# A change to a kernel

A Trainium2 kernel in raw Bass. Each change is traced through the code before it is run; then its result is given, and at the end why.

## The inputs

From the reference program:

~~~python
D_MODEL = 1024
BATCH = 1
SEQ = 512
DEPTH = 1
DEC_BATCH = 1
DEC_SEQ = 512
PAST_LEN = 128
GRID_W = 64
EPS = 1e-6
SSD_HEAD_DIM = 64
D_INNER = D_MODEL // 2
SSD_HEADS = D_INNER // SSD_HEAD_DIM
SSD_GROUPS = 2
SSD_STATE = 64
SSD_CHUNK = 128
CONV_W = 4
CONV_LEFT = (CONV_W - 1) // 2
CONV_CH = D_INNER + 2 * SSD_GROUPS * SSD_STATE
DT_MIN = 0.001
DT_MAX = 0.1
NA_HEADS = 4
NA_HEAD_DIM = D_MODEL // 16
NA_WIDTH = NA_HEADS * NA_HEAD_DIM
NA_MAX_KH = 8
NA_KW = 16
POOL_WINDOWS = (2, 4, 8, 16)
POOL_GROUPS = 4
POOL_WIDTH = D_MODEL - D_INNER - NA_WIDTH
POOL_GROUP_DIM = POOL_WIDTH // POOL_GROUPS
D_MIX = D_INNER + NA_WIDTH + POOL_WIDTH
D_IN = D_INNER + CONV_CH + 2 * SSD_HEADS + 3 * NA_WIDTH + POOL_WIDTH
SPLIT_POINTS = (D_INNER, D_INNER + CONV_CH, D_INNER + CONV_CH + 2 * SSD_HEADS, D_INNER + CONV_CH + 2 * SSD_HEADS + NA_WIDTH, D_INNER + CONV_CH + 2 * SSD_HEADS + 2 * NA_WIDTH, D_INNER + CONV_CH + 2 * SSD_HEADS + 3 * NA_WIDTH)
N_MEM = 256
~~~

The reference program's inputs, by name, type and shape:

~~~text
x_prompt: float32 [1, 512, 1024]
x_sample: float32 [1, 512, 1024]
mem_prompt: float32 [1, 256, 1024]
mem_sample: float32 [1, 256, 1024]
norm_mix: float32 [1, 1024]
w_in: float32 [1, 1024, 2320]
conv_w: float32 [1, 4, 768]
conv_b: float32 [1, 768]
dt_bias: float32 [1, 2, 8]
a_log: float32 [1, 2, 8]
d_skip: float32 [1, 8]
ssd_norm: float32 [1, 512]
na_q_norm: float32 [1, 64]
na_k_norm: float32 [1, 64]
na_rpb: float32 [1, 4, 15, 31]
pool_w: float32 [1, 4, 64, 64]
pool_scale: float32 [1, 256]
w_out: float32 [1, 1024, 1024]
norm_xa: float32 [1, 1024]
norm_mem: float32 [1, 1024]
w_xq: float32 [1, 1024, 512]
w_xkv: float32 [1, 1024, 1024]
xq_norm: float32 [1, 128]
xk_norm: float32 [1, 128]
w_xo: float32 [1, 512, 1024]
norm_ffn: float32 [1, 1024]
w_router_group: float32 [1, 1024, 4]
b_router_group: float32 [1, 4]
w_router_expert: float32 [1, 1024, 32]
b_router_expert: float32 [1, 32]
w_e_gate: float32 [1, 32, 1024, 256]
w_e_up: float32 [1, 32, 1024, 256]
w_e_down: float32 [1, 32, 256, 1024]
~~~

## The kernel

This version passes the check below. Parts that the changes do not touch are left out, as marked.

~~~python
from contextlib import ExitStack
import concourse.bass as bass
import numpy as np
from concourse import mybir
F32 = mybir.dt.float32
F32R = mybir.dt.float32r
F16 = mybir.dt.float16
BF16 = mybir.dt.bfloat16
I32 = mybir.dt.int32
U32 = mybir.dt.uint32
ALU = mybir.AluOpType
ACT = mybir.ActivationFunctionType
AX_X = mybir.AxisListType.X
P = 128
D = 1024
KT = D // P
SEQS = 2
T = 512
TPS = T // P
NT = SEQS * TPS
EPS = 1e-6
NEG = -1e30
SSD_H, SSD_P, SSD_G, SSD_N = 8, 64, 2, 64
D_INNER = SSD_H * SSD_P
CONV_W = 4
GRID_W, ROWS = 64, 8
NA_H, NA_D, NA_KW = 4, 64, 16
RPB_R, RPB_C = 15, 31
POOL_D = 64
OFF_Z, OFF_XBC, OFF_DT = 0, 512, 1280
OFF_Q, OFF_V, OFF_U = 1296, 1808, 2064
N_MEM, XA_H, XA_D = 256, 4, 128
NG, EPG, NE = 4, 8, 32
DE = 256
NO = (2 * NT * P - 1) // P
NL = 8 + NE
U_QK, U_V, U_BCU, U_XS, U_Z = range(5)
U_MK, U_MV, U_OUT0, U_OUT1, U_XQ, U_XO = range(10, 16)
N_RAW = 2
LIMIT = 229344
N_BANKS = 8
N_FIRST = 2
N_CONST = 8
N_INIT = 8
N_RPOOL = 5
ROUND = 2.0 ** 23
def timeline():
    tl = []
    def mixed(main, *others):
        for group in spread(main, *others):
            tl.extend(group)
    def spread(main, *others):
        n, out = len(main), []
        for i, step in enumerate(main):
            out.append(list(step if isinstance(step, list) else [step]))
            for o in others:
                for x in o[len(o) * i // n:len(o) * (i + 1) // n]:
                    out[-1] += x if isinstance(x, list) else [x]
        return out
    def quarters(u):
        return [("w", u, q) for q in range(4)]
# ... lines 62 to 78 left out
        z, norm, h_t = [("z", "z", i) for i in tiles], [("norm", st, i) for i in nxt], [("hT", st, i) for i in nxt]
# ... lines 80 to 96 left out
    for i in range(-2, NT + 2):
        def on(j, *steps):
            return list(steps) if 0 <= j < NT else []
# ... lines 100 to 105 left out
        tl += on(i, ("xav", i))
        tl += on(i + 1, ("xs1", i + 1))
        tl += on(i + 2, ("hn1", "xq", i + 2), ("hn2", "xq", i + 2))
        tl += on(i - 2, ("rank", i - 2), ("slots", i - 2))
        if i == -1:
            tl.append(("norm", "xa", 2))
        if i < 0:
            tl += quarters(U_XO)[2 * i + 4:2 * i + 6]
        tl += on(i - 1, ("norm", "ffn", i - 1))
        tl += on(i, ("xo", i))
        tl += on(i - 1, ("hT", "ffn", i - 1), ("router", i - 1))
    return tl + [("place",)]
def lagged(st, tiles):
    out = []
    for i in tiles:
        out.append([("hn1", st, i)] + ([("hn3", st, i - 1)] if i > tiles[0] else []) + [("hn2", st, i)])
    return out + [[("hn3", st, tiles[-1])]]
def ssd_groups(s):
    dec, y, out = ([(kind, s, c) for c in range(TPS)] for kind in ("sdec", "sy", "sout"))
    back = [[("sback", s, 1), dec[0]]]
    return back + [[y[0]], [dec[1], out[0]], [y[1]], [dec[2], out[1]], [y[2]], [dec[3], out[2]], [y[3]], [out[3]]]
def bank_uses(step):
    kind = step[0]
# ... lines 129 to 157 left out
UNIT_OF = {"qk": U_QK, "z": U_Z, "mk": U_MK, "mv": U_MV, "xq": U_XQ}
class Plan:
    def __init__(self):
        self.tl = timeline()
        self.place = {}
        self.nth = {}
# ... lines 164 to 193 left out
        kind = step[0]
# ... lines 195 to 210 left out
    def unit_last(self, u):
        if u < 10:
            s, k = divmod(u, 5)
            t = s * TPS + TPS - 1
            return {U_QK: ("hn1", "qk", t), U_V: ("vc", s, 1), U_BCU: ("u", s, 1), U_XS: ("conv", s, 3),
                    U_Z: ("z", "z", t)}[k]
        return {U_MK: ("hn1", "mk", 3), U_MV: ("mv", "mv", 3), U_OUT0: ("out", "out", NT - 1, 0),
                U_OUT1: ("out", "out", NT - 1, 1), U_XQ: ("hn1", "xq", NT - 1), U_XO: ("xo", NT - 1)}[u]
    def ht_last(self, use):
        st, i = use[1], use[2]
        return {"mix": ("z", "z", i), "mem": ("mv", "mv", i), "out": ("out", "out", i, 1), "xa": ("hn1", "xq", i)}[st]
def encoder_layer(nc, dram, out):
    plan = Plan()
    TL = plan.tl
    ctx = ExitStack()
    with ctx:
        def sem(name):
            return ctx.enter_context(nc.semaphore(name))
        psum = ExitStack()
        bank = [psum.enter_context(nc.psum_tensor(f"bank{b}", [P, 512], F32)) for b in range(N_BANKS)]
        psum.close()
        xg_ps = ctx.enter_context(nc.psum_tensor("xg_ps", [P, 1024], F32))
        gu_ps = [ctx.enter_context(nc.psum_tensor(f"gu_ps{i}", [P, 512], F32)) for i in range(2)]
        hb_ps = ctx.enter_context(nc.psum_tensor("hb_ps", [P, 512], F32))
        r_ps = ctx.enter_context(nc.psum_tensor("r_ps", [P, 512], F32))
        y_ps = ctx.enter_context(nc.psum_tensor("y_ps", [P, 1024], F32))
        mix_dram = nc.dram_tensor("mix_scratch", (NT, P, KT, P), F32).ap()
        z_dram = nc.dram_tensor("gate_scratch", (NT, P, D_INNER), F32).ap()
        hn_dram = nc.dram_tensor("ffn_rows", (NT * P, D), F32).ap()
        px_dram = nc.dram_tensor("partial_rows", (NT * P, D), F32).ap()
# ... lines 241 to 243 left out
        def sb(name, shape, dt=F32):
            t = stk.enter_context(nc.sbuf_tensor(name, shape, dt))
            at[name] = nc.sbuf_base - int(np.prod(shape[1:])) * 4
            return t
        x_sb = sb("x_sb", [P, NT, D])
# ... lines 249 to 252 left out
        def carve(*shape):
            n = int(np.prod(shape))
            v = xfree[:, taken[0]:taken[0] + n]
            taken[0] += n
            assert taken[0] <= NT * D
            if len(shape) == 2:
                v = v.rearrange("p (a b) -> p a b", a=shape[0])
            elif len(shape) == 3:
                v = v.rearrange("p (a b c) -> p a b c", a=shape[0], b=shape[1])
            return v
# ... lines 263 to 308 left out
        def sm(name, shape, dt=F32):
            return mix_stack.enter_context(nc.sbuf_tensor(name, shape, dt))
# ... lines 311 to 378 left out
        NORMED = {"mix": (xn, gain), "mem": (xn, gain), "xa": (xn, gain), "ffn": (xn_ffn, gain_ffn)}
        def se(name, shape, base, off=0, dt=F32):
            return nc.alloc_sbuf_tensor_at(name, shape, dt, offset=at[base] + off)
# ... lines 382 to 384 left out
        N_EW = len(places)
        eraw = [se(f"eraw{i}", [P, 2048], b, o) for i, (b, o) in enumerate(places)]
        elo = [se(f"elo{i}", [P, 2048], b, o, F32R) for i, (b, o) in enumerate(places)]
        ghi = [se(f"ghi{i}", [P, 2, 4, DE], "x_sb", 2 * K4 * i, F32R) for i in range(3)]
# ... lines 389 to 391 left out
        xg = [se("xg0", [P, D], "Wl1", 2 * K4), se("xg1", [P, D], "Wl1", 3 * K4), se("xg2", [P, D], "xn", 4 * K4)]
        pg = [se(f"pg{i}", [P, D], "xn", K4 * i) for i in range(4)]
        small = [at["xkT"] + 6 * K4]
        def sw(name, shape, dt=F32):
            t = nc.alloc_sbuf_tensor_at(name, shape, dt, offset=small[0])
            small[0] += -(-int(np.prod(shape[1:])) * 4 // 32) * 32
            assert small[0] <= at["router_b"]
            return t
# ... lines 400 to 433 left out
        csum_done = sem("csum_done")
        slots_done = sem("slots_done")
        ids_done = sem("ids_done")
        g_in = sem("g_in")
        g_exp = sem("g_exp")
        vals_done = sem("vals_done")
        vals_full = sem("vals_full")
        meta_done = sem("meta_done")
        count_done = sem("count_done")
        x_st = sem("x_st")
        eraw_ld = [sem(f"eraw_ld{i}") for i in range(N_EW)]
        ghi_done = sem("ghi_done")
        dhi_done = sem("dhi_done")
        glo_done = sem("glo_done")
        first_low = sem("first_low")
        dlo_v = sem("dlo_v")
        dlo_p = sem("dlo_p")
        g_used = sem("g_used")
        d_used = sem("d_used")
        zeroed = sem("zeroed")
        xg_ld = [sem(f"xg_ld{i}") for i in range(3)]
        pg_ld = [sem(f"pg_ld{i}") for i in range(4)]
        xg_full = sem("xg_full")
        xg_high = sem("xg_high")
# ... lines 458 to 475 left out
        def expert(n):
            return n % NG * EPG + n // NG
        def piece(n, j):
            return (3 * n + j) % N_EW, (3 * n + j) // N_EW
        def fill(n, j):
            k, turn = piece(n, j)
            two = sum(x % 3 < 2 for x in range(k, 3 * n + j + 1, N_EW))
            return eraw_ld[k], 16 * (turn + 1 + two)
        def further(eng, body, first=None):
            eng.wait_ge(count_done, 1)
            count = eng.value_load(ovi[0:1, NO:NO + 1], min_val=0, max_val=NO)
            with eng.If(count > 0):
                if first is not None:
                    first()
                with eng.Fori(0, NO) as b:
                    with eng.If(b < count):
                        body(b)
# ... lines 493 to 499 left out
        xn_done = sem("xn_done")
# ... lines 501 to 548 left out
        def pb(step, j=0):
            return bank[plan.place[step, j] % N_BANKS]
        def wait_full(eng, step, j=0):
            n = plan.place[step, j]
            eng.wait_ge(full[n % N_BANKS], n // N_BANKS + 1)
        def wait_released(eng, step, j=0):
            own = plan.own_release(step, j)
            if own:
                eng.wait_ge(named[own[0]], own[1])
            else:
                n = plan.place[step, j]
                eng.wait_ge(free[n % N_BANKS], plan.free_no[step, j])
        def take(pe, step, j=0):
            n = plan.place[step, j]
            if n >= N_BANKS:
                wait_released(pe, *plan.use_at[n - N_BANKS])
            return bank[n % N_BANKS]
        def is_full(step, j=0):
            return full[plan.place[step, j] % N_BANKS]
        def is_free(step, j=0):
            return free[plan.place[step, j] % N_BANKS]
        def raw_of(step):
            return raw[plan.raw_no[step] % N_RAW]
        def wait_raw(eng, step):
            r = plan.raw_no[step]
            eng.wait_ge(raw_full[r % N_RAW], 32 * (r // N_RAW + 1))
        def ht_cols(step):
            i = plan.ht_no[step] % TPS
            return slice(i * P, (i + 1) * P)
        def unit_w(u):
            return Wh[u % 2], Wl[u % 2]
        def nth(*step):
            return plan.nth[step]
# ... lines 582 to 584 left out
        def softmax_step(s, m):
            return ("xs1", m) if s == 2 else ("na1", s, m)
        def sm_no(s, m):
            return softmaxes.index(softmax_step(s, m))
        def xw_no(s, backward, c):
            return 6 * s + (TPS - 1 - c if backward else TPS - 1 + c)
        def second_step(k):
            x = softmaxes[k]
            return ("xs2", x[1]) if x[0] == "xs1" else ("na2",) + x[1:]
        def prob_banks(x):
            return bank_uses(x)
        def wait_transposed(eng, k):
            if k:
                x = second_step(k - 1)
                for half in range(prob_banks(x)):
                    wait_full(eng, x, half)
        conv_steps = [x for x in TL if x[0] == "conv"]
        uses_u = [x[1:] for x in TL if x[0] == "u"]
        def decayed(pool, s, dr, c, per_head, heads):
            if dr:
                if (s, c) != (0, TPS - 1):
                    prev = ("sback", s, c + 1) if c < TPS - 1 else ("sy", s - 1, TPS - 2)
                    wait_full(pool, prev, 3 if prev[0] == "sy" else 0)
            else:
                prev = ("sy", s, c - 1) if c else ("sback", s, 1)
                wait_full(pool, prev, 3 if prev[0] == "sy" else 0)
            pool.tensor_tensor(heads(xw[:, :]), heads(xs[:, c, :]), per_head(wst[:, dr, c, :], SSD_P), ALU.mult)\
                .then_inc(xw_done, 1)
        def wait_na_pool(eng):
            eng.wait_ge(nao_st[SEQS - 1], 16 * 2)
            eng.wait_ge(po_st[SEQS - 1], 16 * 2)
        def wait_mixed(eng):
            eng.wait_ge(ssd_st[SEQS - 1], 16 * TPS)
            eng.wait_ge(nao_st[SEQS - 1], 16 * 2)
            eng.wait_ge(po_st[SEQS - 1], 16 * 2)
        chunks = [(s, c) for s in range(SEQS) for c in range(TPS)]
        def before(kind, step):
            return sum(x[0] == kind for x in TL[:TL.index(step)])
        HN_GROUPS = {"qk": (8, 64), "mk": (4, 128), "xq": (4, 128)}
        STEP_UNIT = {"qk": U_QK, "z": U_Z}
        def unit_for(st, i):
            if st in STEP_UNIT:
                return 5 * (i // TPS) + STEP_UNIT[st]
            return UNIT_OF[st]
        HT_STAGE = {"qk": "mix", "z": "mix", "mk": "mem", "mv": "mem", "xq": "xa"}
        def col_range(u):
            if u < 10:
                return {U_QK: ("w_in", OFF_Q, 512), U_V: ("w_in", OFF_V, 256), U_XS: ("w_in", OFF_XBC, 512),
                        U_Z: ("w_in", OFF_Z, 512)}[u % 5]
            return {U_MK: ("w_xkv", 0, 512), U_MV: ("w_xkv", 512, 512), U_OUT0: ("w_out", 0, 512),
                    U_OUT1: ("w_out", 512, 512), U_XQ: ("w_xq", 0, 512)}[u]
# ... lines 636 to 638 left out
            def released_raw(r):
                step = plan.raws[r]
                if step[0] == "w":
                    sp.wait_ge(w_low, 1 + nth(*step))
                elif step[0] == "norm":
                    sp.wait_ge(xn_done, 1 + nth(*step))
                else:
                    sp.wait_ge(low, 2 * plan.ht_no[step] + 2)
# ... lines 647 to 729 left out
            def more_first():
                sp.wait_ge(o_v, 1)
                sp.wait_ge(g_used, 2 * NE)
            def more(b):
                e = sp.value_load(ovi[0:1, bass.ds(b, 1)], min_val=0, max_val=NE - 1)
                sp.wait_ge(d_used, b + NE)
                for j in range(3):
                    load_piece(e, j, j, f_ld[j])
            further(sp, more, more_first)
        @block.tensor
        def _(pe):
            def three(dst, ah, al, bh, bl, first, last):
                pe.matmul(dst, ah, bh, start=first, stop=False)
                pe.matmul(dst, ah, bl, start=False, stop=False)
                return pe.matmul(dst, al, bh, start=False, stop=last)
            def wait_ht(st, i):
                step = ("mixT", st, i) if st == "out" else ("hT", st, i)
                pe.wait_ge(low, 2 * plan.ht_no[step] + 2)
                return ht_cols(step)
            def wait_unit(u):
                pe.wait_ge(w_low, 1 + nth("w", u, 3))
            def tokens_by_weights(step, st, i, n=512):
                c = wait_ht(HT_STAGE[st], i)
                u = unit_for(st, i)
                wait_unit(u)
                wh, wl = unit_w(u)
                b = take(pe, step)
                for k in range(KT):
                    last = three(b[:, 0:n], hTh[:, k, c], hTl[:, k, c], wh[:, k * 512:k * 512 + n],
                                 wl[:, k * 512:k * 512 + n], k == 0, k == KT - 1)
                last.then_inc(is_full(step), 1)
            def channels_by_tokens(step, s, u, c0, m=P):
                wait_ht("mix", s * TPS + TPS - 1)
                wait_unit(u)
                wh, wl = unit_w(u)
                b = take(pe, step)
                for k in range(KT):
                    w = slice(k * 512 + c0, k * 512 + c0 + m)
                    last = three(b[0:m, :], wh[:, w], wl[:, w], hTh[:, k, :], hTl[:, k, :], k == 0, k == KT - 1)
                last.then_inc(is_full(step), 1)
            pe.wait_ge(first_ld, 16 * N_FIRST)
            for step in TL:
# ... lines 772 to 1022 left out
                elif kind == "router":
                    i = step[1]
                    pe.wait_ge(router_ld, 64)
                    for half in range(2):
                        wait_released(pe, ("hT", "ffn", i), half)
                    pe.wait_ge(r_pool, N_RPOOL)
                    b = take(pe, step)
# ... lines 1030 to 1049 left out
            def turn_rows(n):
                pe.wait_ge(xg_ld[n % 3], 16 * (n // 3 + 1))
                if n:
                    pe.wait_ge(xg_low, 2 * n)
                for k in range(KT):
                    ins = pe.transpose(xg_ps[:, k * P:(k + 1) * P], xg[n % 3][:, k:D:KT], ident[:, :])
                    if k % 4 == 3:
                        ins.then_inc(xg_full, 1)
            def gate_up(n):
                pe.wait_ge(xg_low, 2 * n + 2)
                if n > 1:
                    pe.wait_ge(hb_done, n - 1)
                for j in range(2):
                    g = 2 * n + j
                    if g:
                        pe.wait_ge(glo_done, g)
                    else:
                        pe.wait_ge(first_low, 1)
                    hi, lo = ghi[g % 3], elo[piece(n, j)[0]][:, :].rearrange("p (a k n) -> p a k n", a=2, k=4)
                    for kk in range(4):
                        k = 4 * j + kk
                        last = three(gu_ps[n % 2][:, :].rearrange("p (a n) -> p a n", a=2), xgH[n % 2][:, k, :],
                                     xgL[n % 2][:, k, :], hi[:, :, kk, :], lo[:, :, kk, :], k == 0, k == KT - 1)
                    last.then_inc(g_used, 1)
            def turn_hidden(n):
                pe.wait_ge(hb_done, n + 1)
                if n:
                    pe.wait_ge(hb_low, n)
                for k in range(2):
                    last = pe.transpose(hb_ps[:, k * P:(k + 1) * P], ehb[:, k:DE:2], ident[:, :])
                last.then_inc(hb_full, 1)
# ... lines 1081 to 1109 left out
            def more_first():
                pe.wait_ge(o_v, 1)
                pe.wait_ge(meta_done, 1)
                for j in range(2 * NT):
                    last = pe.matmul(r_ps[:, 0:4 * (NO + 1)].rearrange("p (a b) -> p a b", a=4), oneh_p[:, j, :],
                                     idv3[:, j, :, :], start=j == 0, stop=j == 2 * NT - 1)
                last.then_inc(o_pe, 1)
                pe.wait_ge(hb_done, NE)
                pe.wait_ge(ey_done, NE)
# ... lines 1119 to 1144 left out
        def _(act):
            chain = [0]
            def link(ins):
                chain[0] += 1
                ins.then_inc(a_chain, 1)
                act.wait_ge(a_chain, chain[0])
            n = [0]
            def load(dst, src):
                act.dma_start(dst, src).then_inc(first_ld if n[0] < N_FIRST else const_ld, 16)
                n[0] += 1
            def row(ap, count, offset=0):
                return bass.AP(ap.tensor, offset, [[0, P], [1, count]])
# ... lines 1157 to 1160 left out
            load(rows[:, :], row(dram["l_rows"], 40))
            load(pw_sb[:, :, :], dram["pool_w"][0].rearrange("(m g) c d -> (g c) m d", g=2))
            load(p_inv[:, :, :], dram["c_inv"])
            load(bias_in[:, :, :, :, :], dram["l_bias_in"])
            load(bias_ed[:, :, :, :, :], dram["l_bias_ed"])
            load(mask, dram["c_mask"])
            assert n[0] == N_FIRST + N_CONST
            def copy(dst, src, **kw):
                return act.activation(dst, src, ACT.Copy, **kw)
            for step in TL:
                kind = step[0]
                if kind == "init":
                    act.wait_ge(const_ld, 16 * N_CONST)
                    act.activation(a_row[:, :], a_row[:, :], ACT.Exp).then_inc(init_a, 1)
                elif kind == "w":
                    u, q = step[1], step[2]
                    wait_raw(act, step)
                    if u >= 2:
                        prev = plan.unit_last(u - 2)
                        wait_full(act, prev, bank_uses(prev) - 1)
                    wh, _wl = unit_w(u)
                    src, dst = raw_of(step), wh
                    if u < 10 and u % 5 == U_V:
                        copy(wh[:, q * 1024:(q + 1) * 1024].rearrange("p (k n) -> p k n", k=2)[:, :, 0:272],
                             src[:, :].rearrange("p (k n) -> p k n", k=2)[:, :, 0:272]).then_inc(w_high, 1)
                    else:
                        copy(wh[:, q * 1024:(q + 1) * 1024], src[:, :]).then_inc(w_high, 1)
                elif kind == "norm":
                    st, i = step[1], step[2]
                    k = nth(*step)
                    if k and not (st == "ffn" and i == 0):
                        wait_full(act, [x for x in transposed if (x[1] == "ffn") == (st == "ffn")
                                        and TL.index(x) < TL.index(step)][-1], 1)
                    if st == "ffn" and i:
# ... lines 1195 to 1197 left out
                        src = raw_of(step)[:, :]
                    else:
                        if st == "xa":
                            act.wait_ge(x1, 1 + max(nth("out", "out", i, half) for half in range(2)))
                        else:
                            act.wait_ge(x2, 2 * i + 2)
                        src = x_sb[:, i, :]
                    act.activation(NORMED[st][0][:, :], src, ACT.Square, accum_out=ssq[:, k:k + 1]).then_inc(sq_done, 1)
                    if st == "ffn":
                        act.dma_start(px_dram[i * P:(i + 1) * P, :], x_sb[:, i, :]).then_inc(x_st, 16)
                elif kind == "hT" and step[1] == "ffn":
                    i = step[2]
                    for half in range(2):
                        wait_full(act, step, half)
                        if i and half == 0:
                            wait_full(act, ("router", i - 1))
                        copy(hf[:, 4 * half:4 * half + 4, :], pb(step, half)[:, :].rearrange("p (a b) -> p a b", a=4))\
                            .then_inc(is_free(step, half), 1)
                elif kind in ("hT", "mixT"):
# ... lines 1217 to 1245 left out
                elif kind == "dtp":
                    wait_full(act, step)
                    if step[1]:
                        act.wait_ge(conv_out, 1 + nth("conv", step[1] - 1, 3))
                    copy(cth[0:16, :], pb(step)[0:16, :]).then_inc(is_free(step), 1)
                elif kind == "dtt":
                    wait_full(act, step)
                    if step[1]:
                        act.wait_ge(dt_v, 4 * step[1])
                    copy(dtr[:, :, :].rearrange("p c h -> p (c h)"), pb(step)[:, 0:64]).then_inc(is_free(step), 1)
                elif kind == "vt":
                    s, m = step[1], step[2]
# ... lines 1258 to 1262 left out
                elif kind == "mv":
                    wait_full(act, step)
                    wait_na_pool(act)
                    copy(xv[:, step[2], :], pb(step)[:, :]).then_inc(is_free(step), 1)
                elif kind == "conv":
                    k = nth(*step)
# ... lines 1269 to 1272 left out
                elif kind == "convT":
                    s, m = step[1], step[2]
                    if m <= 4:
# ... lines 1276 to 1282 left out
                        dst = xs[:, :, m * P:(m + 1) * P] if m < 4 else btm[:, :, :]
                        copy(dst, src).then_inc(is_free(step), 1)
                elif kind == "u":
                    wait_full(act, step)
# ... lines 1287 to 1289 left out
                    else:
                        act.wait_ge(init_p, 2)
                    copy(up[:, 8:T + 8], pb(step)[:, :]).then_inc(is_free(step), 1)
                elif kind == "z":
                    k = nth(*step)
# ... lines 1295 to 1344 left out
                elif kind == "xav":
                    wait_full(act, step)
                    if step[1]:
                        wait_full(act, ("xo", step[1] - 1), 1)
                    copy(oTh[:, :], pb(step)[:, :]).then_inc(o_high, 1)
            def rows_high(n):
                if n > 1:
                    act.wait_ge(g_used, 2 * n - 2)
                for half in range(2):
                    act.wait_ge(xg_full, 2 * n + half + 1)
                    copy(xgH[n % 2][:, 4 * half:4 * half + 4, :],
                         xg_ps[:, half * 512:half * 512 + 512].rearrange("p (a b) -> p a b", a=4)).then_inc(xg_high, 1)
            def gate_high(n, j):
                g = 2 * n + j
                act.wait_ge(*fill(n, j))
                if g > 2:
                    act.wait_ge(g_used, g - 2)
                copy(ghi[g % 3][:, :, :, :].rearrange("p a k n -> p (a k n)"), eraw[piece(n, j)[0]][:, :])\
                    .then_inc(ghi_done, 1)
            def down_high(n):
                act.wait_ge(*fill(n, 2))
                if n > 1:
                    act.wait_ge(d_used, n - 1)
                copy(dhi[n % 2][:, :, :].rearrange("p k n -> p (k n)"), eraw[piece(n, 2)[0]][:, :]).then_inc(dhi_done, 1)
            def hidden_tanh(n):
                act.wait_ge(g_used, 2 * n + 2)
                if n:
                    act.wait_ge(hb_done, n)
                act.activation(eth[:, :], gu_ps[n % 2][:, 0:DE], ACT.Tanh, scale=0.5).then_inc(th_done, 1)
            def hidden_high(n):
                act.wait_ge(hb_full, n + 1)
                if n:
                    act.wait_ge(d_used, n)
                copy(hbH[:, :, :], hb_ps[:, 0:2 * P].rearrange("p (a b) -> p a b", a=2)).then_inc(hb_high, 1)
            act.wait_ge(x_st, 16 * NT)
            act.wait_ge(xn_done, 1 + nth("norm", "ffn", NT - 1))
            gate_high(0, 0)
            gate_high(0, 1)
            down_high(0)
            act.wait_ge(ids_done, 1)
            act.wait_ge(g_in, 1)
            act.activation(r_g[:, :, :], r_g[:, :, :], ACT.Exp)
            act.activation(r_t[:, 1, :], r_t[:, 0, :], ACT.Exp).then_inc(g_exp, 1)
            rows_high(0)
            gate_high(1, 0)
            hidden_tanh(0)
# ... lines 1391 to 1403 left out
            def more_first():
                act.wait_ge(g_used, 2 * NE)
                act.wait_ge(hb_low, NE)
            def more(b):
# ... lines 1408 to 1411 left out
                act.wait_ge(f_ld[2], 16 * b + 16)
                copy(dhi[0][:, :, :].rearrange("p k n -> p (k n)"), eraw[2][:, :]).then_inc(f_a, 1)
                act.wait_ge(f_pe, 3 * b + 1)
                copy(xgH[0][:, :, :].rearrange("p a b -> p (a b)"), xg_ps[:, :]).then_inc(f_a, 1)
                act.wait_ge(f_pe, 3 * b + 2)
                act.activation(eth[:, :], gu_ps[0][:, 0:DE], ACT.Tanh, scale=0.5).then_inc(f_a, 1)
                act.wait_ge(f_pe, 3 * b + 3)
                copy(hbH[:, :, :], hb_ps[:, 0:2 * P].rearrange("p (a b) -> p a b", a=2)).then_inc(f_a, 1)
            further(act, more, more_first)
        @block.vector
        def _(dve):
            chain = [0]
            def link(ins):
                chain[0] += 1
                ins.then_inc(s_chain, 1)
                dve.wait_ge(s_chain, chain[0])
            tt, ts, stt = dve.tensor_tensor, dve.tensor_scalar, dve.scalar_tensor_tensor
            dve.wait_ge(first_ld, 16 * N_FIRST)
            def derive_constants():
                dve.wait_ge(const_ld, 16 * N_CONST)
                dve.tensor_copy(tri_r[:, :, :], tri_in).then_inc(init, 1)
                ts(ones_r[:, :], ident[:, :], 0.0, 1.0, ALU.mult, ALU.add).then_inc(init, 1)
                ts(g_na[:, 0:1], g_na[:, 0:1], NA_D ** -0.5, None, ALU.mult).then_inc(init, 1)
                ts(g_xa[:, 0:1], g_xa[:, 0:1], XA_D ** -0.5, None, ALU.mult).then_inc(init, 1)
                ts(cwh[:, :, :], cw[:, :, :], 0.5, None, ALU.mult).then_inc(init, 1)
                ts(cbh[:, :], cb[:, :], 0.5, None, ALU.mult).then_inc(init, 1)
                tt(bias_in[:, :, :, :, :].rearrange("p a b r c -> p (a b r) c"),
                   bias_in[:, :, :, :, :].rearrange("p a b r c -> p (a b r) c"),
                   mask.unsqueeze(1).to_broadcast([P, 4 * ROWS, 32]), ALU.add).then_inc(init, 1)
                dve.wait_ge(init_a, 1)
                ts(a_row[:, :], a_row[:, :], -1.0, None, ALU.mult).then_inc(init, 1)
                dve.wait_ge(init, N_INIT)
                dve.wait_ge(init_p, 2)
            def per_head(v, n):
                return v.unsqueeze(2).to_broadcast([v.shape[0], v.shape[1], n])
            def heads(v, h):
                return v.rearrange("p (h d) -> p h d", h=h)
            def normalise(step):
                w = 256 if step[0] == "xs1" or step[2] < 3 else P
                if step[0] == "xs1":
                    wait_released(dve, step, 1)
                else:
                    dve.wait_ge(exp_done, 1 + nth(*step))
                link(dve.reciprocal(prs[:, :], psm[:, :]))
                tt(prob[:, :, 0:w], prob[:, :, 0:w], per_head(prs[:, :], w), ALU.mult).then_inc(prob_done, 1)
            for step in TL:
                kind = step[0]
                if kind == "init":
                    derive_constants()
                elif kind == "w":
                    u, q = step[1], step[2]
                    dve.wait_ge(w_high, 1 + nth(*step))
                    wh, wl = unit_w(u)
                    cols = slice(q * 1024, (q + 1) * 1024)
                    src, h, lo = raw_of(step)[:, :], wh[:, cols].bitcast(F32), wl[:, cols]
                    if u < 10 and u % 5 == U_V:
                        src, h, lo = (x.rearrange("p (k n) -> p k n", k=2)[:, :, 0:272] for x in (src, h, lo))
                    tt(lo, src, h, ALU.subtract).then_inc(w_low, 1)
                elif kind == "norm":
                    st, i = step[1], step[2]
# ... lines 1472 to 1476 left out
                    to, g = NORMED[st]
                    stt(to[:, :], src, rs[:, k:k + 1], g[:, :], ALU.mult, ALU.mult).then_inc(xn_done, 1)
                elif kind == "mixT" or kind == "hT" and step[1] != "ffn":
                    k = plan.ht_no[step]
                    c = ht_cols(step)
                    for half in range(2):
# ... lines 1483 to 1485 left out
                        tt(hTl[:, f, c], src.rearrange("p (a b) -> p a b", a=4), hTh[:, f, c].bitcast(F32),
                           ALU.subtract).then_inc(low, 1)
                elif kind == "hn1":
                    k = nth(*step)
# ... lines 1490 to 1561 left out
                elif kind == "dtv":
# ... lines 1563 to 1571 left out
                    link(dve.tensor_copy(laH[:, :, :], la[:, :, :]))
                    tt(laL[:, :, :], la[:, :, :], laH[:, :, :].bitcast(F32), ALU.subtract).then_inc(dt_v, 1)
                elif kind == "dt":
                    k = nth(*step)
# ... lines 1576 to 1726 left out
                elif kind == "xav":
                    dve.wait_ge(o_high, step[1] + 1)
                    tt(oTl[:, :], pb(step)[:, :], oTh[:, :].bitcast(F32), ALU.subtract).then_inc(o_low, 1)
                elif kind == "out":
                    i, half = step[2:]
                    wait_full(dve, step)
                    dve.wait_ge(x_ld[i // TPS], 16 * TPS)
                    r = slice(512 * half, 512 * half + 512)
                    tt(x_sb[:, i, r], x_sb[:, i, r], pb(step)[:, :], ALU.add).then_inc(x1, 1)
                elif kind == "xo":
                    i = step[1]
                    for half in range(2):
                        wait_full(dve, step, half)
                        r = slice(512 * half, 512 * half + 512)
                        tt(x_sb[:, i, r], x_sb[:, i, r], pb(step, half)[:, :], ALU.add).then_inc(x2, 1)
                elif kind == "router":
                    i = step[1]
# ... lines 1744 to 1789 left out
            def over(v, n):
                return v.unsqueeze(2).to_broadcast([P, v.shape[1], n])
            def along(v, n):
                return v.unsqueeze(1).to_broadcast([P, n, v.shape[1]])
            wait_released(dve, ("place",))
            tt(r_g[:, :, :], logits[:, :, 0:NG], gm8[:, :, 0:1].to_broadcast([P, NT, NG]), ALU.subtract)
            tt(r_t[:, 0, :], em8[:, :, 1], em8[:, :, 0], ALU.subtract).then_inc(g_in, 1)
            def rows_low(n):
                for half in range(2):
                    dve.wait_ge(xg_high, 2 * n + half + 1)
                    f = slice(4 * half, 4 * half + 4)
                    tt(xgL[n % 2][:, f, :], xg_ps[:, half * 512:half * 512 + 512].rearrange("p (a b) -> p a b", a=4),
                       xgH[n % 2][:, f, :].bitcast(F32), ALU.subtract).then_inc(xg_low, 1)
            def gate_low(n, j):
                g = 2 * n + j
                k = piece(n, j)[0]
                dve.wait_ge(ghi_done, g + 1)
                tt(elo[k][:, :], eraw[k][:, :], ghi[g % 3][:, :, :, :].rearrange("p a k n -> p (a k n)").bitcast(F32),
                   ALU.subtract).then_inc(glo_done, 1)
            def down_low(n):
                k = piece(n, 2)[0]
                dve.wait_ge(dhi_done, n + 1)
                tt(elo[k][:, 0:D], eraw[k][:, 0:D], dhi[n % 2][:, 0, :].bitcast(F32), ALU.subtract).then_inc(dlo_v, 1)
            def hidden(n):
                dve.wait_ge(th_done, n + 1)
                if n:
                    dve.wait_ge(hb_full, n)
                b = gu_ps[n % 2]
                stt(ehb[:, :], eth[:, :], 1.0, b[:, 0:DE], ALU.add, ALU.mult).then_inc(hb_part, 1)
                dve.wait_ge(hb_part, n + 1)
                tt(ehb[:, :], ehb[:, :], b[:, DE:2 * DE], ALU.mult).then_inc(hb_done, 1)
            def hidden_low(n):
                dve.wait_ge(hb_high, n + 1)
                tt(hbL[:, :, :], hb_ps[:, 0:2 * P].rearrange("p (a b) -> p a b", a=2), hbH[:, :, :].bitcast(F32),
                   ALU.subtract).then_inc(hb_low, 1)
            def add_rows(n):
                e = expert(n)
                dve.wait_ge(d_used, n + 1)
                dve.wait_ge(pg_ld[n % 4], 16 * (n // 4 + 1))
                stt(pg[n % 4][:, :], y_ps[:, :], gate_s[:, e:e + 1], pg[n % 4][:, :], ALU.mult, ALU.add)\
                    .then_inc(ey_done, 1)
# ... lines 1831 to 1850 left out
            def slot_values():
                dve.wait_ge(vals_full, 1)
                link(dve.tensor_copy(r_w[:, :, :].rearrange("p a b -> p (a b)"), r_ps[:, 0:3 * NE]))
                link(tt(gate_s[:, :], r_w[:, 1, :], r_w[:, 2, :], ALU.add))
                stt(idf[:, :], r_w[:, 0, :], 5000.0, hrow[:, :], ALU.mult, ALU.add)
                link(ts(hrow2[:, :], hrow[:, :], float(T), 5000.0, ALU.is_lt, ALU.mult))
                link(stt(hrow2[:, :], hrow2[:, :], 5000.0 - T, hrow[:, :], ALU.add, ALU.add))
                stt(ids[:, :], r_w[:, 0, :], -5000.0, hrow2[:, :], ALU.mult, ALU.add)
                link(ts(hrow3[:, :], hrow[:, :], 5000.0, None, ALU.add))
                stt(idp[:, :], r_w[:, 0, :], -5000.0, hrow3[:, :], ALU.mult, ALU.add).then_inc(meta_done, 1)
            def whole_blocks(dst, src):
                link(ts(dst, src, 1.0 / P, 0.5 / P - 0.5, ALU.mult, ALU.add))
                link(ts(dst, dst, ROUND, None, ALU.add))
                link(ts(dst, dst, ROUND, 0.0, ALU.subtract, ALU.max))
            def counts():
                dve.memset(ov[:, 2, :], 1.0)
                link(ts(n_e[:, :], r_ps[:, 3 * NE:4 * NE], 1.0, None, ALU.subtract))
                whole_blocks(ov[:, 0, :], n_e[:, :])
                link(dve.tensor_tensor_scan(ov[:, 1, :], ov[:, 2, :], ov[:, 0, :], 0.0, ALU.mult, ALU.add))
                link(tt(ov[:, 3, :], ov[:, 1, :], ov[:, 0, :], ALU.subtract))
                dve.tensor_copy(ovi[:, NO:NO + 1], ov[:, 1, NE - 1:NE]).then_inc(count_done, 1)
# ... lines 1872 to 1936 left out
            def more(b):
# ... lines 1938 to 1945 left out
                tt(elo[2][:, :], eraw[2][:, :], dhi[0][:, :, :].rearrange("p k n -> p (k n)").bitcast(F32),
                   ALU.subtract).then_inc(f_v, 1)
                dve.wait_ge(f_a, 4 * b + 2)
                tt(xgL[0][:, :, :].rearrange("p a b -> p (a b)"), xg_ps[:, :],
                   xgH[0][:, :, :].rearrange("p a b -> p (a b)").bitcast(F32), ALU.subtract).then_inc(f_v, 1)
                dve.wait_ge(f_a, 4 * b + 3)
                stt(ehb[:, :], eth[:, :], 1.0, gu_ps[0][:, 0:DE], ALU.add, ALU.mult).then_inc(f_v, 1)
# ... lines 1953 to 1955 left out
                tt(hbL[:, :, :], hb_ps[:, 0:2 * P].rearrange("p (a b) -> p a b", a=2), hbH[:, :, :].bitcast(F32),
                   ALU.subtract).then_inc(f_v, 1)
                dve.wait_ge(d_used, b + NE + 1)
                stt(pg[0][:, :], y_ps[:, :], fgate[:, 0:1], pg[0][:, :], ALU.mult, ALU.add).then_inc(f_v, 1)
            further(dve, more, more_first)
        @block.gpsimd
        def _(pool):
            chain = [0]
            def link(ins):
                chain[0] += 1
                ins.then_inc(p_chain, 1)
                pool.wait_ge(p_chain, chain[0])
            def rsqrt(dst, tmp, src, scale, eps):
                link(pool.tensor_scalar(tmp, src, scale, eps, ALU.mult, ALU.add))
                return pool.tensor_tensor(dst, tmp, neghalf[:, 0:src.shape[1]], ALU.pow)
            def per_head(v, n):
                return v.unsqueeze(2).to_broadcast([v.shape[0], v.shape[1], n])
            def heads(v, h=SSD_H):
                return v.rearrange("p (h d) -> p h d", h=h)
# ... lines 1975 to 1980 left out
            for step in TL:
# ... lines 1982 to 1988 left out
                elif kind == "gain":
                    name = {"mem": "norm_mem", "xa": "norm_xa", "ffn": "norm_ffn"}[step[1]]
                    pool.wait_ge(xn_done, before("norm", step))
                    if step[1] == "ffn":
                        wait_mixed(pool)
# ... lines 1994 to 2011 left out
                elif kind == "hT" and step[1] == "ffn":
                    i = step[2]
                    pool.wait_ge(xn_done, 1 + nth("norm", "ffn", i))
                    pool.dma_start(hn_dram[i * P:(i + 1) * P, :], xn_ffn[:, :]).then_inc(hn_st, 16)
                elif kind == "hn1":
# ... lines 2017 to 2087 left out
                    wait_released(pool, step)
                    pool.dma_start(mix_dram[s * TPS + c, :, 0:4, :], y1[:, :].rearrange("p (a b) -> p a b", a=4)).then_inc(ssd_st[s], 16)
                elif kind == "nav" and step[2] == 3:
                    s = step[1]
                    wait_released(pool, step)
                    for pair in range(2):
                        pool.dma_start(mix_dram[s * TPS:(s + 1) * TPS, :, 4 + pair, :].rearrange("c p t -> p c t"),
                                       nao[:, pair, :].rearrange("p (c t) -> p c t", c=TPS)).then_inc(nao_st[s], 16)
            wait_full(pool, ("xo", NT - 1), 1)
            for t in (xg[0], xg[1], xg[2]) + tuple(pg):
                ins = pool.memset(t[:, :], 0.0)
            ins.then_inc(zeroed, 1)
            pool.wait_ge(zeroed, 1)
            pool.wait_ge(ghi_done, 1)
            k = piece(0, 0)[0]
            pool.tensor_tensor(elo[k][:, :], eraw[k][:, :], ghi[0][:, :, :, :].rearrange("p a k n -> p (a k n)").bitcast(F32),
                               ALU.subtract).then_inc(first_low, 1)
            last_row, last_half = pool.to_reg(NT * P - 1), pool.to_reg(T - 1)
            def fetch(to, table, idx, bound):
                return pool.indirect_dma_start(out=to, out_offset=None, in_=table,
                                               in_offset=bass.IndirectOffsetOnAxis(ap=idx, axis=0),
                                               bounds_check=bound, oob_is_err=False)
            def spread_rows(table, idx, frm, bound):
                return pool.indirect_dma_start(out=table, out_offset=bass.IndirectOffsetOnAxis(ap=idx, axis=0), in_=frm,
                                               in_offset=None, bounds_check=bound, oob_is_err=False)
            def gather_rows(n):
                e = expert(n)
                if n > 2:
                    pool.wait_ge(xg_full, 2 * n - 4)
                fetch(xg[n % 3][:, :], hn_dram, idh[:, e:e + 1], last_row).then_inc(xg_ld[n % 3], 16)
            def gather_sums(n):
                e = expert(n)
                if n > 3:
                    pool.wait_ge(out_st[n % 4], 48 * (n // 4))
                fetch(pg[n % 4][:, :], px_dram, idh[:, e:e + 1], last_row).then_inc(pg_ld[n % 4], 16)
            def store_rows(n):
                e = expert(n)
                pool.wait_ge(ey_done, n + 1)
                done, rows_ = out_st[n % 4], pg[n % 4][:, :]
                spread_rows(out[0][0], idp[:, e:e + 1], rows_, last_half).then_inc(done, 16)
                spread_rows(out[1][0], ids[:, e:e + 1], rows_, last_half).then_inc(done, 16)
                spread_rows(px_dram, idf[:, e:e + 1], rows_, last_row).then_inc(done, 16)
            def down_low(n):
                k = piece(n, 2)[0]
                pool.wait_ge(dhi_done, n + 1)
                pool.tensor_tensor(elo[k][:, D:2 * D], eraw[k][:, D:2 * D], dhi[n % 2][:, 1, :].bitcast(F32),
                                   ALU.subtract).then_inc(dlo_p, 1)
            pool.wait_ge(ids_done, 1)
            gather_rows(0)
            gather_rows(1)
            pool.wait_ge(x_st, 16 * NT)
            gather_sums(0)
            gather_rows(2)
            down_low(0)
            gather_sums(1)
            down_low(1)
            gather_rows(3)
            pool.wait_ge(meta_done, 1)
            for n in range(1, NE):
                if n > 1:
                    store_rows(n - 2)
                if n + 1 < NE:
                    gather_sums(n + 1)
                if n + 3 < NE:
# ... lines 2152 to 2158 left out
            def more_first():
                pool.wait_ge(o_v, 1)
                pool.tensor_tensor(anchor[:, :], token0[:, 0:1], token1[:, 0:1], ALU.add).then_inc(anchored, 1)
            def more(b):
                pool.wait_ge(f_id, b + 1)
                pool.wait_ge(anchored, 3 * b + 1)
                pool.tensor_tensor(anchor[:, :], token0[:, 0:1], token1[:, 0:1], ALU.add).then_inc(anchored, 1)
                fetch(xg[0][:, :], hn_dram, fid[0][:, 0:1], last_row).then_inc(f_row, 16)
                fetch(pg[0][:, :], px_dram, fid[0][:, 0:1], last_row).then_inc(f_row, 16)
                pool.wait_ge(f_v, 6 * b + 6)
                pool.wait_ge(anchored, 3 * b + 2)
                pool.tensor_tensor(anchor[:, :], token0[:, 0:1], token1[:, 0:1], ALU.add).then_inc(anchored, 1)
                spread_rows(out[0][0], fid[2][:, 0:1], pg[0][:, :], last_half).then_inc(out_st[0], 16)
                spread_rows(out[1][0], fid[3][:, 0:1], pg[0][:, :], last_half).then_inc(out_st[0], 16)
                spread_rows(px_dram, fid[1][:, 0:1], pg[0][:, :], last_row).then_inc(out_st[0], 16)
                pool.wait_ge(out_st[0], 48 * b + 48 * (NE // 4) + 48)
                pool.wait_ge(anchored, 3 * b + 3)
# ... lines 2176 to 2206 left out
_INS = ["x_prompt", "x_sample", "mem_prompt", "mem_sample", "norm_mix", "w_in", "conv_w", "conv_b", "dt_bias", "a_log",
# ... lines 2208 to 2210 left out
def kernel(**inputs):
# ... lines 2212 to 2219 left out
    for name, a in arrays.items():
        dram[name] = nc.dram_tensor(name, a.shape, mybir.dt.from_np(a.dtype), kind="ExternalInput").ap()
    outs = [nc.dram_tensor(n, (1, T, D), F32, kind="ExternalOutput").ap() for n in ("y_prompt", "y_sample")]
# ... lines 2223 to 2228 left out
~~~

## The check

Each version is built for the chip and then run in the instruction-level simulator with its race detector on. The run must end, and the outputs must be finite and agree with the reference within bounds. A version can fail by a data race, a semaphore race, a deadlock, NaN or inf, wrong values, a read of memory that it has not written, or a refusal by the build. The simulator fills memory that was never written with NaN and refuses most reads of bytes that still belong to an earlier tile.

## Change 1, to the kernel above

~~~diff
--- before.py
+++ after.py
@@ -112,6 +112,8 @@
         if i < 0:
             tl += quarters(U_XO)[2 * i + 4:2 * i + 6]
         tl += on(i - 1, ("norm", "ffn", i - 1))
+        if i == NT:
+            tl.append(("pre",))
         tl += on(i, ("xo", i))
         tl += on(i - 1, ("hT", "ffn", i - 1), ("router", i - 1))
     return tl + [("place",)]
@@ -440,12 +442,11 @@
         vals_full = sem("vals_full")
         meta_done = sem("meta_done")
         count_done = sem("count_done")
-        x_st = sem("x_st")
+        x_st = [sem(f"x_st{i}") for i in range(NT)]
         eraw_ld = [sem(f"eraw_ld{i}") for i in range(N_EW)]
         ghi_done = sem("ghi_done")
         dhi_done = sem("dhi_done")
         glo_done = sem("glo_done")
-        first_low = sem("first_low")
         dlo_v = sem("dlo_v")
         dlo_p = sem("dlo_p")
         g_used = sem("g_used")
@@ -1061,10 +1062,7 @@
                     pe.wait_ge(hb_done, n - 1)
                 for j in range(2):
                     g = 2 * n + j
-                    if g:
-                        pe.wait_ge(glo_done, g)
-                    else:
-                        pe.wait_ge(first_low, 1)
+                    pe.wait_ge(glo_done, g + 1)
                     hi, lo = ghi[g % 3], elo[piece(n, j)[0]][:, :].rearrange("p (a k n) -> p a k n", a=2, k=4)
                     for kk in range(4):
                         k = 4 * j + kk
@@ -1167,11 +1165,26 @@
             assert n[0] == N_FIRST + N_CONST
             def copy(dst, src, **kw):
                 return act.activation(dst, src, ACT.Copy, **kw)
+            def stored(i):
+                act.wait_ge(x_st[i], 16)
+                act.wait_ge(x_st[i + 1], 16)
+                act.wait_ge(xn_done, 1 + nth("norm", "ffn", i + 1))
+            def gate_high(n, j):
+                g = 2 * n + j
+                act.wait_ge(*fill(n, j))
+                if g > 2:
+                    act.wait_ge(g_used, g - 2)
+                else:
+                    stored(2 * g)
+                copy(ghi[g % 3][:, :, :, :].rearrange("p a k n -> p (a k n)"), eraw[piece(n, j)[0]][:, :])\
+                    .then_inc(ghi_done, 1)
             for step in TL:
                 kind = step[0]
                 if kind == "init":
                     act.wait_ge(const_ld, 16 * N_CONST)
                     act.activation(a_row[:, :], a_row[:, :], ACT.Exp).then_inc(init_a, 1)
+                elif kind == "pre":
+                    gate_high(0, 0)
                 elif kind == "w":
                     u, q = step[1], step[2]
                     wait_raw(act, step)
@@ -1204,7 +1217,7 @@
                         src = x_sb[:, i, :]
                     act.activation(NORMED[st][0][:, :], src, ACT.Square, accum_out=ssq[:, k:k + 1]).then_inc(sq_done, 1)
                     if st == "ffn":
-                        act.dma_start(px_dram[i * P:(i + 1) * P, :], x_sb[:, i, :]).then_inc(x_st, 16)
+                        act.dma_start(px_dram[i * P:(i + 1) * P, :], x_sb[:, i, :]).then_inc(x_st[i], 16)
                 elif kind == "hT" and step[1] == "ffn":
                     i = step[2]
                     for half in range(2):
@@ -1354,17 +1367,14 @@
                     act.wait_ge(xg_full, 2 * n + half + 1)
                     copy(xgH[n % 2][:, 4 * half:4 * half + 4, :],
                          xg_ps[:, half * 512:half * 512 + 512].rearrange("p (a b) -> p a b", a=4)).then_inc(xg_high, 1)
-            def gate_high(n, j):
-                g = 2 * n + j
-                act.wait_ge(*fill(n, j))
-                if g > 2:
-                    act.wait_ge(g_used, g - 2)
-                copy(ghi[g % 3][:, :, :, :].rearrange("p a k n -> p (a k n)"), eraw[piece(n, j)[0]][:, :])\
-                    .then_inc(ghi_done, 1)
             def down_high(n):
                 act.wait_ge(*fill(n, 2))
                 if n > 1:
                     act.wait_ge(d_used, n - 1)
+                elif n:
+                    wait_full(act, ("xo", NT - 1), 1)
+                else:
+                    stored(NT - 2)
                 copy(dhi[n % 2][:, :, :].rearrange("p k n -> p (k n)"), eraw[piece(n, 2)[0]][:, :]).then_inc(dhi_done, 1)
             def hidden_tanh(n):
                 act.wait_ge(g_used, 2 * n + 2)
@@ -1376,9 +1386,6 @@
                 if n:
                     act.wait_ge(d_used, n)
                 copy(hbH[:, :, :], hb_ps[:, 0:2 * P].rearrange("p (a b) -> p a b", a=2)).then_inc(hb_high, 1)
-            act.wait_ge(x_st, 16 * NT)
-            act.wait_ge(xn_done, 1 + nth("norm", "ffn", NT - 1))
-            gate_high(0, 0)
             gate_high(0, 1)
             down_high(0)
             act.wait_ge(ids_done, 1)
@@ -1454,10 +1461,18 @@
                     dve.wait_ge(exp_done, 1 + nth(*step))
                 link(dve.reciprocal(prs[:, :], psm[:, :]))
                 tt(prob[:, :, 0:w], prob[:, :, 0:w], per_head(prs[:, :], w), ALU.mult).then_inc(prob_done, 1)
+            def gate_low(n, j):
+                g = 2 * n + j
+                k = piece(n, j)[0]
+                dve.wait_ge(ghi_done, g + 1)
+                tt(elo[k][:, :], eraw[k][:, :], ghi[g % 3][:, :, :, :].rearrange("p a k n -> p (a k n)").bitcast(F32),
+                   ALU.subtract).then_inc(glo_done, 1)
             for step in TL:
                 kind = step[0]
                 if kind == "init":
                     derive_constants()
+                elif kind == "pre":
+                    gate_low(0, 0)
                 elif kind == "w":
                     u, q = step[1], step[2]
                     dve.wait_ge(w_high, 1 + nth(*step))
@@ -1800,12 +1815,6 @@
                     f = slice(4 * half, 4 * half + 4)
                     tt(xgL[n % 2][:, f, :], xg_ps[:, half * 512:half * 512 + 512].rearrange("p (a b) -> p a b", a=4),
                        xgH[n % 2][:, f, :].bitcast(F32), ALU.subtract).then_inc(xg_low, 1)
-            def gate_low(n, j):
-                g = 2 * n + j
-                k = piece(n, j)[0]
-                dve.wait_ge(ghi_done, g + 1)
-                tt(elo[k][:, :], eraw[k][:, :], ghi[g % 3][:, :, :, :].rearrange("p a k n -> p (a k n)").bitcast(F32),
-                   ALU.subtract).then_inc(glo_done, 1)
             def down_low(n):
                 k = piece(n, 2)[0]
                 dve.wait_ge(dhi_done, n + 1)
@@ -2094,14 +2103,10 @@
                         pool.dma_start(mix_dram[s * TPS:(s + 1) * TPS, :, 4 + pair, :].rearrange("c p t -> p c t"),
                                        nao[:, pair, :].rearrange("p (c t) -> p c t", c=TPS)).then_inc(nao_st[s], 16)
             wait_full(pool, ("xo", NT - 1), 1)
-            for t in (xg[0], xg[1], xg[2]) + tuple(pg):
+            for t in xg:
                 ins = pool.memset(t[:, :], 0.0)
             ins.then_inc(zeroed, 1)
             pool.wait_ge(zeroed, 1)
-            pool.wait_ge(ghi_done, 1)
-            k = piece(0, 0)[0]
-            pool.tensor_tensor(elo[k][:, :], eraw[k][:, :], ghi[0][:, :, :, :].rearrange("p a k n -> p (a k n)").bitcast(F32),
-                               ALU.subtract).then_inc(first_low, 1)
             last_row, last_half = pool.to_reg(NT * P - 1), pool.to_reg(T - 1)
             def fetch(to, table, idx, bound):
                 return pool.indirect_dma_start(out=to, out_offset=None, in_=table,
@@ -2135,11 +2140,12 @@
             pool.wait_ge(ids_done, 1)
             gather_rows(0)
             gather_rows(1)
-            pool.wait_ge(x_st, 16 * NT)
+            for i in range(NT):
+                pool.wait_ge(x_st[i], 16)
             gather_sums(0)
             gather_rows(2)
+            gather_sums(1)
             down_low(0)
-            gather_sums(1)
             down_low(1)
             gather_rows(3)
             pool.wait_ge(meta_done, 1)
~~~

### Trace

1. Hunks in order.
 - `timeline`: appends `("pre",)` once, at i = NT = 8.
 - Semaphores: `x_st` becomes eight semaphores; `first_low` goes.
 - PE `gate_up`: waits `glo_done >= g + 1` for every g.
 - ACT: adds `stored(i)`; `gate_high` moves above the loop, with `stored(2 * g)` for g <= 2; a `pre` branch runs `gate_high(0, 0)`.
 - ACT: the px stores increment `x_st[i]`; `down_high` gains two waits; the blanket waits before `gate_high(0, 0)` go.
 - DVE: `gate_low` moves up; `pre` runs `gate_low(0, 0)`.
 - Pool: the memsets of `pg` and the Pool subtraction into `elo` go; eight `x_st` waits replace one; `gather_sums(1)` now precedes `down_low(0)`.

2. Position of `pre`. At i = 8 the list gets `("norm","ffn",7)`, then `pre`, no `xo` because 8 is outside 0..7, then `("hT","ffn",7)` and `("router",7)`. So `xo` 7, emitted at i = 7, and all eight ffn norms precede `pre` on each engine. The `gate_high` and `gate_low` definitions stand above their loops, so both names exist at use.

3. How do PE, SP, Pool and the Plan treat the unknown kind? `bank_uses` and `Plan.__init__` are partly left out. Bankless kinds such as `norm` and `gain` already live in the list, and printed branches compare kinds by name. Nothing printed gives `pre` a bank; the rest cannot be decided.

4. Does `gate_high(0,0)` overwrite live `x_sb`? `ghi[i]` is [P,2,4,256] F32R, 8192 bytes, at offset 2*K4*i; one x tile is 4096 bytes. With K4 = 4096, ghi0 covers tiles 0 and 1, ghi1 covers 2 and 3, ghi2 covers 4 and 5. Calls:
 - g=0: `stored(0)` waits `x_st[0]`, `x_st[1]` and the `xn_done` of ffn norm 1.
 - g=1: `stored(2)` covers tiles 2, 3.
 - g=2: `stored(4)` covers 4, 5.
 The DVE norm `stt` reads the tile and increments `xn_done`; the px DMA reads it and increments `x_st[i]` by 16. ACT's own Square precedes the DVE step through `sq_done`. DVE's `xo` add precedes the norm through `x2`. All readers are covered before each overwrite. The Trainium skill's DMA page says only the full 16 means the data has landed; each wait is for a full 16 on a semaphore with one DMA.

5. `dhi`: its placement lines are left out. `down_high(0)` waits `stored(6)`, which includes the last ffn `xn_done`. Everything after it on ACT, including `down_high(1)`, therefore follows that norm, which follows `xo` 7. The former blanket order toward `dhi[1]` still holds, and `wait_full(act, ("xo", 7), 1)` repeats part of it. From g=3 on, `g_used` waits are as before.

6. Can `pre` deadlock? DVE waits `ghi_done >= 1`, given by ACT at its `pre`. ACT there waits `xn_done` from an earlier DVE step, `x_st[0]` and `x_st[1]` from DMAs it issued at norms 0 and 1, and `fill(0,0)`. For that fill k=0, turn=0, two=1, giving `eraw_ld[0] >= 32`. The issuing SP lines are left out. If SP held that load until hT or router 7, a cycle would form, since ACT's hT 7 copies now sit behind `pre`. No printed line shows such a wait; this remains an open risk.

7. `elo[0]` now comes from DVE before Pool's `xo` wait. Are those bytes free? `eraw` and `elo` take the same `(b, o)` from `places`, so the load already owns them. ACT waits for the load, reads `eraw[0]`, increments `ghi_done`; DVE waits 1 and subtracts in place elementwise, as it does for every other gate piece. F32R output on DVE is the form used there too. No unordered access.

8. Counts of `glo_done`. Formerly piece (0,0) used `first_low`, and (0,1) produced 1, hence `>= g`. Now (0,0) produces 1, (0,1) produces 2, (1,0) produces 3, and PE waits 1, 2, 3; for the last, n=31, j=1, g=63, it waits 64. The producers are all DVE, in queue order. The (0,1) call is in left-out lines, but the old `>= g` shows that exactly one increment per later g existed.

9. Removing the Pool subtraction removes `pool.wait_ge(ghi_done, 1)`, which implied all px stores and the last norm. Who needed it? `gather_rows(0)` has `ids_done`; its `hn_dram` source is written by Pool's own queue on `hn_st`, and the last of those stores was never ordered by `ghi_done`. `gather_sums(0)` reads `px_dram` and now has eight waits of 16, so all rows have landed. `down_low(0)` keeps `dhi_done`.

10. Moving `gather_sums(1)` before `down_low(0)` drops a `dhi_done` wait ahead of it. It writes pg1. Are earlier users of that memory finished? The old code memset all `pg` directly after `wait_full(pool, ("xo", 7), 1)` with no other wait, so that wait and Pool's earlier ones had to free the bytes. The new DMA comes later still, behind `ids_done` and `x_st`. Ordered.

11. `zeroed`: the last memset is now xg2. The Trainium skill's GPSIMD page says each core takes N+1 after finishing its share of N, while the semaphore gates completion over all cores. Each core's xg0 and xg1 shares precede its xg2 share, so the wait still covers all three before gathers.

12. Who writes padded rows of `pg` now? `fetch` uses `bounds_check` with `oob_is_err=False`, so rows with an index out of range keep old bytes. `add_rows` reads all 128 partitions: `y * gate + pg`. Stale content affects only its own row, with no contraction over partitions. The stores use `idp`, `ids` and `idf` with bounds, and padded slots are skipped if `hrow` is out of range there; its derivation is left out, but the old code would have stored zero-based rows otherwise. So stale values do not reach an output.

13. Could the stale bytes be never-written NaN? pg0 is `xn` itself, fully written by the norms. pg1 to pg3 lie over the bytes after it; their occupants are left out. Mix-phase buffers there are likely written, but unwritten partitions would give an invalid read. The rows of `xg` pass through `pe.transpose` and a contraction, and those memsets remain. This is the weakest place.

14. Semaphore total: +7 for `x_st`, -1 for `first_low`, a growth of 6; the total cannot be formed.

15. Weighing: no printed line gives a certain fault. The riskiest new access is `add_rows` reading padded `pg` rows without the memset, closed as to values by row independence and bounded stores, and open as to NaN under pg1 to pg3. Next is the SP fill behind `pre`. The `x_sb` overwrite is closed by `stored`. The forecast is a pass, with an uninitialised read as the main alternative.

Verdict before the run: it passes the check (chance of passing: 68 in 100).

### Result

The version produced NaN or inf.

~~~text
NonfiniteError: pg2_88 has 4320 nan elements, 3.2958984375%
~~~

## Trying a fix

Step 13 names it: `for t in xg:` no longer zeroes `pg`, and `fetch` skips out-of-range rows. `pg2_88` therefore likely keeps never-written columns there: 4320 of 128 x 1024 elements, the printed 3.2958984375%. A repair must define every `pg` row before its first gather.

~~~diff
--- before.py
+++ after.py
@@ -2104,5 +2104,5 @@
                                        nao[:, pair, :].rearrange("p (c t) -> p c t", c=TPS)).then_inc(nao_st[s], 16)
             wait_full(pool, ("xo", NT - 1), 1)
-            for t in xg:
+            for t in (xg[0], xg[1], xg[2]) + tuple(pg):
                 ins = pool.memset(t[:, :], 0.0)
             ins.then_inc(zeroed, 1)
~~~

All four `pg` tiles are zeroed after `wait_full(pool, ("xo", NT - 1), 1)`, as in the passing kernel, and `zeroed` is waited for before any gather. Rows skipped by the first gather into each tile then hold zeros. No semaphore or space is added. The early `pre` step, `stored` and the moved `gather_sums(1)` stay. The remaining risk is an ordering fault in those parts that the NaN hid; the run got far enough to make a deadlock at `pre` unlikely. Chance of passing: 90 in 100.

The patched version passed the check.

The run confirms that zeroed `pg` tiles remove the NaN and that early `pre` and the moved `gather_sums(1)` pass with them; it was not run on a chip. The patch cures the fault for the check and gives up one part: `gather_rows(0)` again waits for the `pg` memsets. "must define every `pg` row" is too wide: `pg0` lies on `xn`, which the norms write. Never-written columns are a guess at left-out lines.

## Why change 1 failed

The deciding rule comes from the check and the message: a NaN on the way fails the version, whether or not it is stored. `add_rows` reads all 128 partitions of `pg[n % 4]` and writes them back. Before the change, the memsets over `tuple(pg)`, completed through `zeroed`, protected those reads.

A chip is most likely unharmed: `stt` works per partition and `store_rows` uses bounded indices. If the store indices of empty slots were in range, the passing kernel too would write rows belonging to no token. The lines giving `hrow` and `idh` are left out, and no chip run is shown.

On a chip. Only the checker objects to this; by the code and the pages no harm to the result on a chip follows (not run).

The trace in hindsight. Step 13 reached the place and let it go: "Mix-phase buffers there are likely written". That was assumed, with the occupants unseen. Step 12 closed the same access with "stale values do not reach an output", but the check also fails on NaN on the way. The printed code gave the warning: `oob_is_err=False` makes a gather that may skip rows, and `se(f"pg{i}", [P, D], "xn", K4 * i)` puts only `pg0` on `xn`'s own 4096 bytes per partition. Step 15 then ranked "an uninitialised read" as the main alternative; the reported class was NaN. The second risk, the SP load behind `pre` in step 6, was not what the message reported. The patched version keeps `pre` unchanged and ran to its end, so no deadlock showed in the simulator.

To carry over. When a change removes the memset of a buffer filled by an indirect gather with `oob_is_err=False`, check who writes the skipped rows before a full-tile read. Under this check, showing that those rows are never stored is not enough.
